# A change to a kernel

A Trainium2 kernel in raw Bass. Each change is traced through the code before it is run; then its result is given, and at the end why.

## The inputs

From the reference program:

~~~python
D_MODEL = 1024
BATCH = 1
SEQ = 512
DEPTH = 1
HEAD_DIM = 64
A_HEADS = D_MODEL // 128
B_HEADS = D_MODEL // 256
C_HEADS = D_MODEL // 256
A_DIM = A_HEADS * HEAD_DIM
B_DIM = B_HEADS * HEAD_DIM
C_DIM = C_HEADS * HEAD_DIM
D_MIX = A_DIM + B_DIM + C_DIM
IN_SPLITS = (A_DIM, A_DIM, A_DIM, A_HEADS, 2 * B_DIM, B_DIM, B_HEADS, B_HEADS, B_DIM, C_DIM, C_DIM, C_DIM, C_DIM)
IN_WIDTH = 3 * A_DIM + A_HEADS + 4 * B_DIM + 2 * B_HEADS + 4 * C_DIM
Q_BLOCK = 128
MLSTM_CHUNK = 64
HGRN_CHUNK = 16
MLSTM_CONV = 4
FFN_CONV = 3
D_FF = ((8 * D_MODEL // 3 + 255) // 256) * 256
EPS = 1e-6
ROPE_THETA = 10000.0
NORM_EPS = 1e-6
DIFF_HEADS = 4
DIFF_HEAD_DIM = 64
DIFF_V_DIM = 2 * DIFF_HEAD_DIM
DIFF_WIDTH = DIFF_HEADS * DIFF_V_DIM
DIFF_QK_COLS = DIFF_HEADS * 2 * DIFF_HEAD_DIM
MLA_HEADS = 4
MLA_NOPE = 128
MLA_ROPE = 64
MLA_V = 128
MLA_Q_RANK = 384
MLA_KV_RANK = 256
MLA_WIDTH = MLA_HEADS * MLA_V
IN_COLS = sum(SPLIT_SIZES)
_drawn_inputs = setup_inputs
def setup_inputs(seed=0):
    out = dict(first_inputs(seed))
    for name, value in second_inputs(seed + 1).items():
        if name != "x":
            out[name + "_2"] = value
    return out
def setup_inputs(seed=0):
    import zlib
    import numpy as np
    out = dict(_drawn_inputs(seed))
    spreads = {}
    factors = {'a_q_g': 5.184,
     'a_k_g': 5.099,
     'out_g': 4.174,
     'norm_ffn_g': 4.647,
     'ffn_conv_b': 4.396,
     'norm_in_2': 3.403,
     'diff_lambda_q1_2': 43.584,
     'diff_lambda_q2_2': 8.0,
     'diff_lambda_k2_2': 8.0,
     'diff_subln_2': 22.538,
     'mla_q_norm_2': 8.0,
     'mla_kv_norm_2': 8.0,
     'diff_lambda_k1_2': 8.0}
    for name, (base, spread) in spreads.items():
        noise = np.random.default_rng([zlib.crc32(name.encode()), seed]).standard_normal(out[name].shape)
        drawn = base * np.exp(spread * noise) if base else spread * noise
        out[name] = __import__('jax').numpy.asarray(drawn.astype(out[name].dtype))
    for name, factor in factors.items():
        out[name] = (out[name] * factor).astype(out[name].dtype)
    return out
~~~

## The kernel

This version passes the check below. Parts that the changes do not touch are left out, as marked.

~~~python
from contextlib import ExitStack
import numpy as np
import concourse.bass as bass
from concourse import mybir
F32 = mybir.dt.float32
F32R = mybir.dt.float32r
BF16 = mybir.dt.bfloat16
I32 = mybir.dt.int32
ACT = mybir.ActivationFunctionType
ALU = mybir.AluOpType
AX = mybir.AxisListType
P = 128
T = 512
NB = T // P
D = 1024
KD = D // P
HD = 64
AH, BH, CH = 8, 4, 4
# ... lines 19 to 31 left out
OFF_AQ, OFF_AK, OFF_AV, OFF_AF, OFF_BQK, OFF_BV, OFF_BI, OFF_BF, OFF_BO, OFF_CQ, OFF_CF, OFF_CI, OFF_CG, _ = (
    int(v) for v in np.cumsum([0, 512, 512, 512, 8, 512, 256, 4, 4, 256, 256, 256, 256, 256]))
OFF_DQ, OFF_DK, OFF_DV, OFF_DG, OFF_CQ2, OFF_CKV, OFF_KR, OFF_MG, OFF_GD, OFF_GM, _ = (
    int(v) for v in np.cumsum([0, 512, 512, 512, 512, 384, 256, 64, 512, 1024, 1024]))
# ... lines 36 to 51 left out
        at, n = CCOL[name]
# ... lines 53 to 70 left out
def two_blocks(nc, x_d, w_in_d, b_in_d, w_gate_d, w_out_d, w_up_d, w_down_d, pos_d, w_in2_d, lam_d, w_uq_d, w_ukv_d,
               w_pd_d, w_pm_d, w_out2_d, g_mix_d, g_fin_d, par_d, con_d, out_d):
    ctx = ExitStack()
    with ctx:
# ... lines 75 to 81 left out
        first_hi, first_split, w_hi_done, w_lo_done = (sem(n) for n in ("first_hi", "first_split", "w_hi_done", "w_lo_done"))
# ... lines 83 to 100 left out
        n_sq, n_acc, n_mm, n_rs, col_mm, n_hi, n_lo = (sem(n) for n in ("n_sq", "n_acc", "n_mm", "n_rs", "col_mm", "n_hi", "n_lo"))
# ... lines 102 to 106 left out
        dif_s_mm, dif_m, dif_e, dif_c, dif_t_mm, dif_pt, dif_v_mm, dif_o_free = (
            sem(n) for n in ("dif_s_mm", "dif_m", "dif_e", "dif_c", "dif_t_mm", "dif_pt", "dif_v_mm", "dif_o_free"))
        yd_sq, yd_rs, yd_n = (sem(n) for n in ("yd_sq", "yd_rs", "yd_n"))
        lat_sq, lat_rs, lat_t, lat_hi, lat_lo = (sem(n) for n in ("lat_sq", "lat_rs", "lat_t", "lat_hi", "lat_lo"))
        mla_s_mm, mla_m, mla_e, mla_t_mm, mla_pt, mla_v_mm, mla_o_free = (
            sem(n) for n in ("mla_s_mm", "mla_m", "mla_e", "mla_t_mm", "mla_pt", "mla_v_mm", "mla_o_free"))
# ... lines 113 to 117 left out
        tile_done = sem("tile_done")
# ... lines 119 to 128 left out
        identb = sb("identb", [P, P], BF16, 102.5)
        maskb = sb("maskb", [P, P], BF16, 102.75)
# ... lines 131 to 171 left out
        on = sb("on", [P, AH, HD], F32, M + 60)
# ... lines 173 to 190 left out
        dq = sb("dq", [P, 4, T], F32, M + 26)
        dk = sb("dk", [P, 4, T], F32, M + 34)
        dv = sb("dv", [P, NB, T], F32, M + 42)
# ... lines 194 to 197 left out
        PT2 = [sb(f"PT2{i}", [P, T], F32, M + 92 + 2 * i) for i in range(2)]
        kr = sb("kr", [P, T], F32, M + 96)
        cosR = sb("cosR", [P, T], F32, M + 98)
        sinR = sb("sinR", [P, T], F32, M + 100)
        P2 = [sb(f"P2{i}", [P, T], F32, M + 108 + 2 * i) for i in range(4)]
        rsl = sb("rsl", [P, T], F32, M + 98)
        zs = sqn
        on2 = sb("on2", [P, 4, P], F32, M + 22)
        sq2 = sb("sq2", [P, 4, P], F32, M + 24)
        qn = sb("qn", [P, 4, T], F32, M + 26)
        kn = sb("kn", [P, 4, T], F32, M + 34)
        mv = sb("mv", [P, NB, T], F32, M + 42)
        qr = sb("qr", [P, 2, T], F32, M + 108)
        Pm = [sb(f"Pm{i}", [P, T], F32, M + (112, 114, 106, 24)[i]) for i in range(4)]
        smg = sb("smg", [P, 4, T], F32, M + 50)
        latH = [sb(f"latH{i}", [P, T], F32R, M + (66, 68, 70, 72, 102)[i]) for i in range(5)]
        latS = [sb(f"latS{i}", [P, T], F32, M + (66, 68, 70, 72, 102)[i]) for i in range(5)]
        lat = [sb(f"lat{i}", [P, T], F32, M + (82, 84, 86, 88, 116)[i]) for i in range(5)]
        latL = [sb(f"latL{i}", [P, T], F32R, M + (82, 84, 86, 88, 116)[i]) for i in range(5)]
# ... lines 217 to 227 left out
        bank = [ctx.enter_context(nc.psum_tensor(f"bank{i}", [P, T], F32)) for i in range(6)]
# ... lines 229 to 231 left out
        def pc(name, i=0, n=1, r=slice(0, P)):
            return par[r, PCOL[name][0] + i:PCOL[name][0] + i + n]
        ident = cc("ident")
# ... lines 235 to 241 left out
        rs_col = sm(4)
# ... lines 243 to 248 left out
        nmx = sm(4)
        rsum = sm(16)
        recA, msA, rsA = sm(8), sm(8), sm(8)
        rsum2, rec2, rec4, wgt2 = sm(16), sm(2), sm(4), sm(2)
# ... lines 253 to 262 left out
        def chunk(name, *areas):
            parts, at = [], 0
            for sources in areas:
                if not isinstance(sources, list):
                    sources = [sources]
                nk, n = sources[0].shape[1], sum(src.shape[2] for src in sources)
                parts.append((at, nk, n, sources))
                at += nk * n
            assert at <= SLOT
            chunk_of[name] = len(chunks)
            chunks.append((name, parts, at))
# ... lines 274 to 276 left out
        def tile(name, of=None):
            tile_at[name] = len(tiles)
            tiles.append(name)
            if of is not None:
                last_use[chunk_of[of]] = len(tiles) - 1
# ... lines 282 to 285 left out
        k_in2 = w_in2_d.rearrange("(k p) n -> p k n", p=P)
        k_uq = w_uq_d.rearrange("(k p) (h n) -> p k h n", p=P, h=4)
# ... lines 288 to 291 left out
        order = []
        def stage(*s):
            order.append(s)
# ... lines 295 to 314 left out
        for kind, at in (("a_q", OFF_AQ), ("a_k", OFF_AK), ("a_v", OFF_AV)):
            for i in range(2):
                in_chunk(f"{kind}{i}", at + 256 * i)
        def in_tile(kind, i, of):
            if (kind, i) in tile_at:
                last_use[chunk_of[of]] = tile_at[kind, i]
            else:
                tile((kind, i), of)
            stage(kind, i)
        begun = {}
        def begin(kind, i, until):
            if (kind, i) not in begun:
                tile((kind, i))
            stage("begin", kind, i, begun.get((kind, i), 0), until)
            begun[kind, i] = until
# ... lines 330 to 335 left out
        def two_halves(kind, i, of, between=(), after=()):
# ... lines 337 to 355 left out
        for kind, i, of in (("c_i", 0, "c_i"), ("c_i", 1, "c_i"), ("b_qk", 0, "b_qk0"), ("b_qk", 1, "b_qk0"),
                            ("b_qk", 2, "b_qk1"), ("b_qk", 3, "b_qk1"), ("c_g", 0, "c_g"), ("c_g", 1, "c_g")):
# ... lines 358 to 419 left out
        for h, (kind, i, of) in enumerate([("a_q", 3, "a_q1")] + [("a_k", i, f"a_k{i // 2}") for i in range(4)]):
# ... lines 421 to 442 left out
        fox = [(qb, h) for qb in range(NB) for h in range(AH)]
        def attention(name, heads, norm, fill_at):
            n = NB * heads
            for u in range(n + 8):
                if name == "dif":
                    if u < n:
                        stage(name + "_s", u)
                elif u % 2 == 0 and u < n:
                    stage(name + "_s", u)
                    stage(name + "_s", u + 1)
                if name == "dif" and 1 <= u < n + 1:
                    stage(name + "_c", u - 1)
                if 2 <= u < n + 2:
                    stage(name + "_t", u - 2)
# ... lines 457 to 463 stand in the diff
                            tile((norm, qb))
                        stage(kind, qb)
                for f in fill_at.get(u, []):
                    if f[0] in no_tile:
                        stage(*f)
                    elif len(f) == 3 and isinstance(f[2], int):
                        begin(*f)
                    elif len(f) == 3:
                        in_tile(*f)
# ... lines 473 to 479 stand in the diff
            1: [("a_v", 2, "a_v1"), ("yb", 0), ("yb", 1), ("a_v", 1, 1)], 2: [("a_v", 1, "a_v0")], 3: [("a_v", 3, 1)],
            4: [("y_split", 0), ("a_v", 3, "a_v1")], 5: [("y_low", 0), ("y_split", 1)], 6: [("y_low", 1), ("y_split", 2)],
            7: [("y_low", 2), ("y_split", 3), ("wo_b", 0, 2)], 8: [("y_low", 3)], 9: [("wo_b", 0, 4)] + wo_b(0),
# ... lines 483 to 521 left out
                down_half(0)
        stage("hid_flush")
# ... lines 524 to 562 stand in the diff
                    if c >= 1:
                        in_tile(kind, i, of)
# ... lines 565 to 574 left out
                if c == 3:
                    stage("final", i)
# ... lines 577 to 586 stand in the diff
                c = due.pop(tile_at[s])
                order.append(("w_hi", c))
                late.append(("w_lo", c))
        assert not due and not late
        landed = []
        for c, (name, parts, n) in enumerate(chunks):
            landed.append((landed[c - 2] if c >= 2 else 0) + 16 * sum(len(sources) for _, _, _, sources in parts))
        def wait_split(engine, c):
            if c < FIRST:
# ... lines 596 to 598 left out
        def upto(name):
            return tile_at[name] + 1
        def bank_free(name):
            return ring_free[tile_at[name] % 2]
        def drains(name):
            return tile_at[name] // 2 + 1
        def at_ring(name):
            return ring[tile_at[name] % 2]
        def v3(ap, b):
            return ap.rearrange("p (a b) -> p a b", b=b)
# ... lines 609 to 612 left out
        def nrm_bank(n):
            return bank[4]
# ... lines 615 to 620 stand in the diff
        def _(sp):
# ... lines 622 to 667 left out
        def _(pe):
# ... lines 669 to 686 left out
            def channels(name, of, col, acts, nk=KD, part=0, before=None, turn=0, begun=0, until=None):
                out = at_ring(name) if begun else open_bank(name)
                wh, wl = weights(of, part)
                ah, al = acts
                pairs = [((wh[:, k, col:col + P], wl[:, k, col:col + P]), (ah[:, (k + turn) % KD, :], al[:, (k + turn) % KD, :]))
                         for k in range(begun, until or nk)]
                mm = product(out[:], pairs, before=before, first=(begun == 0), last=until is None)
                if until is None:
                    mm.then_inc(tile_done, 1)
# ... lines 696 to 711 left out
            for s in order:
# ... lines 713 to 882 left out
                elif kind == "fox_v":
# ... lines 884 to 888 left out
                    if qb % 2 == 0 and h % 4 == 0:
                        of = ("a_v", 2 * (h // 4) + qb // 2)
# ... lines 891 to 905 left out
                elif kind == "begin" and s[1] in ("a_v", "b_v", "c_i"):
                    of = f"a_v{s[2] // 2}" if s[1] == "a_v" else s[1]
                    tokens(s[1:3], of, s[2] % 2, act, begun=s[3], until=s[4])
                elif kind == "begin" and s[1] in ("b_qk", "a_q", "a_k"):
# ... lines 910 to 915 stand in the diff
                    channels(s[1:3], "gate0", P * s[2], act, before=first, turn=KD // 2, begun=s[3], until=s[4])
                elif kind == "begin":
                    _, name, j, k0, k1 = s
                    out = at_ring((name, j)) if k0 else open_bank((name, j))
# ... lines 920 to 950 left out
                elif kind in ("gate", "up"):
                    def first(k):
                        pe.wait_ge(n_lo, KD // 2 + k + 1)
                    channels(s, f"{kind}{s[1] // 2}", P * (s[1] % 2), act, before=first if s == ("gate", 0) else None, turn=KD // 2,
                             begun=begun.get(s, 0))
                elif kind == "down":
                    half, j = s[1:]
                    k0, nk = half * FHALF[0], FHALF[half]
                    def first(k):
                        pe.wait_ge(hid_lo, k0 + k + 1)
                    out = open_bank(s)
                    wh, wl = weights(f"down{half}{j}")
                    product(out[:], [((wh[:, k, :], wl[:, k, :]), (hidH[:, (k0 + k) % HSLOT, :], hidL[:, (k0 + k) % HSLOT, :]))
# ... lines 964 to 978 stand in the diff
                    pe.wait_ge(lat_sq, which[-1] + 1)
# ... lines 980 to 982 left out
                elif kind in ("qn", "qr", "kn"):
                    i = s[1]
                    if i == 0:
                        pe.wait_ge(lat_lo, 5 if kind == "kn" else 3)
# ... lines 987 to 996 left out
                    first = 3 if kind == "kn" else 0
                    product(out[:], [(w, (latH[first + k][:], latL[first + k][:])) for k, w in enumerate(st)]).then_inc(tile_done, 1)
                elif kind == "mv":
# ... lines 1000 to 1002 left out
                    of = [w.rearrange("p k (h n) -> p k h n", h=4) for w in (wh, wl)]
# ... lines 1004 to 1006 left out
                elif kind == "dif_s":
                    u = s[1]
                    qb, h = dif[u]
                    n = (qb + 1) * P
                    if u == 0:
# ... lines 1012 to 1023 stand in the diff
                    pe.wait_ge(dif_c, u + 1)
# ... lines 1025 to 1031 stand in the diff
                    qb, h = dif[u]
                    name = kind[:3]
                    vals = dv if name == "dif" else mv
# ... lines 1035 to 1046 stand in the diff
                    qb = s[1]
# ... lines 1048 to 1052 left out
                elif kind == "mla_s":
# ... lines 1054 to 1056 left out
                    if u == 0:
                        for b in range(2, 4):
                            pe.wait_ge(bank_free(("mv", b)), drains(("mv", b)))
                        pe.wait_ge(rope_done, 11)
                    if u % 2 == 1:
                        continue
# ... lines 1063 to 1074 stand in the diff
                    pe.wait_ge(mla_e, u + 1)
# ... lines 1076 to 1082 stand in the diff
                    if i == 0:
                        pe.wait_ge(o_lo, NB if kind == "pd" else 2 * NB)
                    at = 0 if kind == "pd" else 4
                    channels(s, f"pj{i // 2}", P * (i % 2), (oH[:, at:at + 4, :], oL[:, at:at + 4, :]), nk=4, part=0 if kind == "pd" else 1)
                elif kind == "out":
# ... lines 1088 to 1090 left out
                    def first(k):
                        pe.wait_ge(m_lo, k + 1)
                    for e in range(2):
# ... lines 1094 to 1096 left out
                        product(to, [((mH[:, k, t], mL[:, k, t]), (wh[:, k, :], wl[:, k, :])) for k in range(KD)], last=False,
                                before=first if (c, i, e) == (0, 0, 0) else None)
# ... lines 1099 to 1102 left out
        def _(act):
            steps = [0]
            def step():
                steps[0] += 1
# ... lines 1107 to 1118 stand in the diff
                if kind == "w_hi":
                    c = s[1]
# ... lines 1121 to 1123 left out
                    A(whi[c % 3][:, 0:n], raw[c % 2][:, 0:n], ACT.Identity).then_inc(w_hi_done, 1)
# ... lines 1125 to 1247 left out
                elif kind == "y_split":
                    i = s[1]
                    src = (bo if i < 2 else cg)[:, i % 2, :]
# ... lines 1251 to 1260 left out
                elif kind == "n_sq":
                    i, j = s[1:]
                    src = ("wo_a", j) if i == 0 else ("down", 1, j)
                    act.wait_ge(bank_free(src), drains(src))
                    before = (KD - 1) * i + max(j - 2, 0)
                    if before >= 1:
                        act.wait_ge(n_acc, before)
                    A(sacc[:] if j == 0 else sqn[j % 2][:], xT[:, j, :], ACT.Square).then_inc(n_sq, 1)
                elif kind == "n_split":
                    i, j = s[1:]
                    if i == 0 and j == KD // 2:
                        act.wait_ge(tile_done, upto(("wo_a", KD - 1)))
# ... lines 1273 to 1278 stand in the diff
                    A(rsn[:], rsn[:], ACT.Exp, scale=-0.5).then_inc(n_rs, 1)
                elif kind == "up":
                    i = s[1]
                    act.wait_ge(conv_g, i + 1)
                    A(cvg[i % 2][:], cvg[i % 2][:], ACT.Silu).then_inc(silu_ready, 1)
                    if i >= 1:
                        act.wait_ge(hidden, i)
                        A(hidH[:, (i - 1) % HSLOT, :], hid[(i - 1) % 2][:], ACT.Identity).then_inc(hid_hi, 1)
# ... lines 1287 to 1296 left out
                elif kind in ("dq", "dk", "qr", "kr"):
                    n = {"dq": 0, "dk": 4, "kr": 8, "qr": 9}[kind] + s[1]
                    act.wait_ge(tile_done, upto(s))
                    if n >= 2:
                        act.wait_ge(rope_done, n - 1)
                    z, o = zs[n % 2], at_ring(s)
                    for g in range(4):
                        f = g ^ 1
# ... lines 1305 to 1314 stand in the diff
                    n = (qb + 1) * P
# ... lines 1316 to 1318 left out
                    for m in range(2):
                        act.wait_ge(dif_m, 2 * u + m + 1)
                        if m == 0:
                            if u >= 2:
# ... lines 1323 to 1329 stand in the diff
                    n = (dif[u][0] + 1) * P
# ... lines 1331 to 1337 stand in the diff
                    for h in range(4):
                        A(sq2[:, h, :], on2[:, h, :], ACT.Square, accum_out=ms2[:, h:h + 1]).then_inc(yd_sq, 1)
                    act.wait_ge(yd_sq, 4 * qb + 4)
                    A(ms2, ms2, ACT.Ln, bias=cc("eps"), scale=1.0 / P).then_inc(act_step, 1)
                    act.wait_ge(act_step, step())
                    A(rs2, ms2, ACT.Exp, scale=-0.5).then_inc(yd_rs, 1)
# ... lines 1344 to 1351 left out
                        act.wait_ge(tile_done, upto(("mv", 3)))
# ... lines 1353 to 1357 left out
                elif kind == "lat_norm":
                    i = s[1]
                    act.wait_ge(tile_done, upto(s))
                    if i == 0:
                        act.wait_ge(rope_done, 9)
                    else:
                        act.wait_ge(lat_t, 3)
                    A(rsl[:], at_ring(s)[:], ACT.Ln, bias=cc("eps"), scale=1.0 / (384, 256)[i]).then_inc(bank_free(s), 1)
# ... lines 1366 to 1382 stand in the diff
                    n = (qb + 1) * P
# ... lines 1384 to 1390 stand in the diff
                    of = (kind[:2], i)
                    act.wait_ge(bank_free(of), drains(of))
# ... lines 1393 to 1427 left out
        def _(dve):
            steps = [0]
# ... lines 1430 to 1432 left out
            TT, TS, STT, CP = dve.tensor_tensor, dve.tensor_scalar, dve.scalar_tensor_tensor, dve.tensor_copy
            def wide(ap, n):
                return ap.unsqueeze(2).broadcast_to([ap.shape[0], ap.shape[1], n])
            def low(hi, full, dst):
                return TT(dst, full, hi.bitcast(F32), ALU.subtract)
            dve.memset(zeros[:], 0.0).then_inc(zeros_ready, 1)
            for s in order:
# ... lines 1440 to 1798 left out
                elif kind == "rope_tables":
# ... lines 1800 to 1808 left out
                    for which in range(2):
# ... lines 1810 to 1821 left out
                        src = angT
                        for part in parts:
                            STT(dst[:], turn[:], -part, src[:], ALU.mult, ALU.add).then_inc(dve_step, 1)
                            dve.wait_ge(dve_step, step())
                            src = dst
# ... lines 1827 to 1836 left out
                    for m in range(2):
                        TT(lamm[:, m, :], lv[:, m, 0, :], lv[:, m, 1, :], ALU.mult).then_inc(dve_step, 1)
                        dve.wait_ge(dve_step, step())
                        dve.tensor_reduce(lams[:, m:m + 1], lamm[:, m, :], AX.X, ALU.add).then_inc(lam_s, 1)
                    dve.wait_ge(lam_e, 1)
                    TT(nlam, lame[:, 1:2], lame[:, 0:1], ALU.subtract).then_inc(dve_step, 1)
                    dve.wait_ge(dve_step, step())
# ... lines 1844 to 1850 stand in the diff
                    if n == 0:
# ... lines 1852 to 1856 left out
                    c, sn = (cosT, sinT) if kind == "qr" else (cosR, sinR)
                    dve.wait_ge(rope_z, n + 1)
                    STT(dst, at_ring(s)[:], sc, c[:], ALU.mult, ALU.mult).then_inc(bank_free(s), 1)
                    STT(zs[n % 2][:], zs[n % 2][:], sc, sn[:], ALU.mult, ALU.mult).then_inc(dve_step, 1)
# ... lines 1861 to 1866 stand in the diff
                    dve.wait_ge(dve_step, step())
                elif kind == "dv":
                    i = s[1]
                    half, e = i // 2, i % 2
                    dve.wait_ge(tile_done, upto(s))
# ... lines 1872 to 1880 left out
                elif kind in ("gd", "gm"):
                    i = s[1]
                    dve.wait_ge(tile_done, upto(s))
                    if i >= 2:
                        dve.wait_ge(gated_d if kind == "gd" else gated_m, i - 1)
                    TT((sgd if kind == "gd" else sgm)[i % 2][:], at_ring(s)[:], rsn[:], ALU.mult).then_inc(bank_free(s), 1)
                elif kind == "dif_s":
                    u = s[1]
                    qb, h = dif[u]
# ... lines 1890 to 1896 stand in the diff
                    qb, h = dif[u]
                    n = (qb + 1) * P
                    dve.wait_ge(dif_e, 2 * u + 2)
# ... lines 1900 to 1905 left out
                    a, b = P2[2 * (u % 2)], P2[2 * (u % 2) + 1]
                    STT(a[:, 0:n], b[:, 0:n], w, a[:, 0:n], ALU.mult, ALU.add).then_inc(dif_c, 1)
                elif kind == "mla_s":
                    u = s[1]
# ... lines 1910 to 1916 stand in the diff
                    n = (qb + 1) * P
# ... lines 1918 to 1924 stand in the diff
                    o_free, v_mm = (dif_o_free, dif_v_mm) if own else (mla_o_free, mla_v_mm)
                    dve.wait_ge(v_mm, 4 * (qb + 1))
                    at = (8 if own else 4) * (qb % 2)
                    dve.reciprocal(rec4, rsum2[:, at:at + 4]).then_inc(dve_step, 1)
# ... lines 1929 to 1935 stand in the diff
                elif kind in ("yd", "ym"):
                    qb = s[1]
                    dve.wait_ge(tile_done, upto(s))
# ... lines 1939 to 1941 left out
                    if kind == "yd":
                        STT(yt2[:], v3(at_ring(s)[:], P), gsub, gate[:, :, t], ALU.mult, ALU.mult).then_inc(bank_free(s), 1)
                    else:
                        TT(yt2[:], v3(at_ring(s)[:], P), gate[:, :, t], ALU.mult).then_inc(bank_free(s), 1)
                elif kind in ("yd_l", "ym_l"):
# ... lines 1947 to 1949 left out
                    first = 0 if kind == "yd_l" else 4
                    dve.wait_ge(o_hi, n + 1)
# ... lines 1952 to 1965 stand in the diff
                    dve.wait_ge(gd_on if kind == "pd" else gm_on, i + 1)
                    dst = (mt if kind == "pd" else mt2)[i % 2]
                    src = (sgd if kind == "pd" else sgm)[i % 2]
# ... lines 1969 to 2006 left out
def kernel(**inputs):
# ... lines 2008 to 2015 left out
        at, n = PCOL[name]
# ... lines 2017 to 2020 left out
    for name, at, n in (("b_aq", OFF_AQ, 512), ("b_ak", OFF_AK, 512), ("b_bqk", OFF_BQK, 512), ("b_bo", OFF_BO, 256),
                        ("b_cq", OFF_CQ, 256), ("b_cf", OFF_CF, 256), ("b_cg", OFF_CG, 256)):
# ... lines 2023 to 2033 left out
    for row, at, n in ((0, OFF_AF, AH), (32, OFF_BI, BH), (64, OFF_BF, BH)):
# ... lines 2035 to 2044 left out
    for name, v in send:
        v = _np.ascontiguousarray(v)
        arrays[f"in_{name}"] = v
        args.append(nc.dram_tensor(f"in_{name}", v.shape, _mybir.dt.from_np(v.dtype), kind="ExternalInput").ap())
    args.append(nc.dram_tensor("out_0", (T, D), F32, kind="ExternalOutput").ap())
# ... lines 2050 to 2052 left out
~~~

## The check

Each version is built for the chip and then run in the instruction-level simulator with its race detector on. The run must end, and the outputs must be finite and agree with the reference within bounds. A version can fail by a data race, a semaphore race, a deadlock, NaN or inf, wrong values, a read of memory that it has not written, or a refusal by the build. The simulator fills memory that was never written with NaN and refuses most reads of bytes that still belong to an earlier tile.

## Change 1, to the kernel above

~~~diff
--- before.py
+++ after.py
@@ -457,7 +457,7 @@
                 if 3 <= u < n + 3:
                     stage(name + "_v", u - 3)
                 steps = {"ya": ("ya_n", "ya_v", "ya_s", "ya", "ya_l"), "yd": ("yd_n", "yd_s", "yd", "yd_l"), "ym": ("ym_n", "ym", "ym_l")}[norm]
-                for late, kind in enumerate(steps, 4):
+                for late, kind in enumerate(steps, 4 if name == "fox" else 3):
                     qb = (u - late) // heads
                     if (u - late) % heads == heads - 1 and 0 <= qb < NB:
                         if kind == norm:
@@ -473,7 +473,7 @@
                     else:
                         tile(f)
                         stage(*f)
-        no_tile = ("y_split", "y_low", "gate_act", "lat_t")
+        no_tile = ("y_split", "y_low", "gate_act", "lat_t", "lat_l", "qr_rot", "hold_lo", "lo")
         def wo_b(*js):
             return [("wo_b", j, f"wo_b{j // 4}") for j in js]
         attention("fox", AH, "ya", {
@@ -524,39 +524,76 @@
         down_half(1)
         def in2_chunk(name, *areas):
             chunk(name, *[[k_in2[:, :, at:at + n] for at, n in area] for area in areas])
-        for kind, at in (("dq", OFF_DQ), ("dk", OFF_DK), ("dv", OFF_DV)):
+        for kind, at in (("dq", OFF_DQ), ("dk", OFF_DK)):
             for c in range(2):
                 in2_chunk(f"{kind}{c}", [(at + 256 * c, 256)])
-            for i in range(4):
-                in_tile(kind, i, f"{kind}{i // 2}")
-                if (kind, i) == ("dq", 0):
-                    stage("n_sum", 1)
-                if (kind, i) == ("dk", 3):
-                    stage("rs_col")
-        for c in range(2):
-            in2_chunk(f"dg{c}", [(OFF_DG + 256 * c, 256)])
+        in2_chunk("cq1", [(OFF_CQ2 + 256, P)], [(OFF_KR, 64)] * 2)
         in2_chunk("cq0", [(OFF_CQ2, 256)])
-        in2_chunk("cq1", [(OFF_CQ2 + 256, P)], [(OFF_KR, 64)] * 2)
         in2_chunk("ckv", [(OFF_CKV, 256)])
+        for kind, at in (("dv", OFF_DV), ("dg", OFF_DG)):
+            for c in range(2):
+                in2_chunk(f"{kind}{c}", [(at + 256 * c, 256)])
+        in2_chunk("gd0", [(OFF_GD, 256)])
+        chunk("uqr", [k_uq[:, :, h, 128:192] for h in range(4)])
         chunk("uqn", *[k_uq[:, :, h, 0:128] for h in range(4)])
-        chunk("uqr", [k_uq[:, :, h, 128:192] for h in range(4)])
         chunk("ukv", k_ukv)
         for c in range(2):
             in2_chunk(f"mg{c}", [(OFF_MG + 256 * c, 256)])
         dif = mla = [(qb, h) for qb in range(NB) for h in range(4)]
-        lats = [("lat", i, ("cq0", "cq0", "cq1", "ckv", "ckv")[i]) for i in range(5)]
+        LAT_OF = ("cq0", "cq0", "cq1", "ckv", "ckv")
+        begin("dq", 0, 6)
+        begin("dq", 1, 3)
+        stage("n_sum", 1)
+        begin("dq", 1, 6)
+        for i in range(4):
+            in_tile("dq", i, f"dq{i // 2}")
+        for i in range(4):
+            in_tile("dk", i, f"dk{i // 2}")
+        stage("rs_col")
+        in_tile("kr", 0, "cq1")
+        for i in (2, 0, 1, 3, 4):
+            in_tile("lat", i, LAT_OF[i])
+            if i == 3:
+                tile(("lat_norm", 0))
+                stage("lat_norm", 0)
+        for n in range(3):
+            stage("lat_t", n)
+        in_tile("dv", 0, "dv0")
+        tile(("lat_norm", 1))
+        stage("lat_norm", 1)
+        for n in range(3):
+            stage("lat_l", n)
+        in_tile("dv", 1, "dv0")
+        for n in range(3, 5):
+            stage("lat_t", n)
+        in_tile("dv", 2, "dv1")
+        for n in range(3, 5):
+            stage("lat_l", n)
+        in_tile("dv", 3, "dv1")
+        def half_of(kind, i):
+            return (kind, i, KD // 2)
+        def rest_of(kind, i):
+            of = {"kr": "cq1", "qn": "uqn", "qr": "uqr", "kn": "ukv", "mv": "ukv"}.get(kind, f"{kind}{i // 2}")
+            return (kind, i, LAT_OF[i] if kind == "lat" else of)
         attention("dif", 4, "yd", {
-            0: [("dg", 0, "dg0")], 1: [("dg", 1, "dg0")], 2: [("dg", 2, "dg1")], 3: [("dg", 3, "dg1"), ("gate_act", "dg")],
-            4: lats[0:1], 5: lats[1:2], 7: lats[2:3], 8: [("kr", 0, "cq1")], 9: [("lat_norm", 0)], 10: lats[3:4], 11: [("lat_t", 0)],
-            12: lats[4:5], 13: [("lat_norm", 1)],
-            18: [("lat_t", 1)] + [("qn", i, "uqn") for i in range(4)], 19: [("qr", 0, "uqr"), ("qr", 1, "uqr")],
-            20: [("kn", i, "ukv") for i in range(4)], 21: [("mv", i, "ukv") for i in range(4)],
-            22: [("mg", i, f"mg{i // 2}") for i in range(4)]})
+            0: [half_of("dg", 0), rest_of("dg", 0)], 1: [half_of("dg", 1)], 2: [rest_of("dg", 1)], 3: [half_of("dg", 2)],
+            4: [rest_of("dg", 2)], 5: [half_of("dg", 3)], 6: [rest_of("dg", 3), ("gate_act", "dg")], 7: [half_of("gd", 0)],
+            8: [rest_of("gd", 0)], 9: [half_of("gd", 1)], 11: [("hold_lo", True), rest_of("gd", 1)],
+            15: [rest_of("qn", 0)], 16: [rest_of("qr", 0), ("lo",)], 17: [rest_of("qn", 1), ("qr_rot", 0)], 18: [rest_of("qr", 1), rest_of("qn", 2), ("qr_rot", 1)],
+            19: [rest_of("qn", 3)], 20: [rest_of("kn", 0), rest_of("kn", 1)],
+            21: [rest_of("kn", 2), ("lo",), rest_of("kn", 3)], 22: [rest_of("mv", 0), rest_of("mv", 1), ("lo",), ("hold_lo", False)]})
+        for i in range(4):
+            in_tile("mg", i, f"mg{i // 2}")
+            if i < 2:
+                in_tile("mv", 2 + i, "ukv")
+        stage("gate_act", "mg")
         for c in range(4):
-            chunk(f"gd{c}", k_in2[:, :, OFF_GD + 256 * c:OFF_GD + 256 * c + 256])
-            chunk(f"gm{c}", k_in2[:, :, OFF_GM + 256 * c:OFF_GM + 256 * c + 256])
+            if c >= 1:
+                in2_chunk(f"gd{c}", [(OFF_GD + 256 * c, 256)])
+            in2_chunk(f"gm{c}", [(OFF_GM + 256 * c, 256)])
             chunk(f"pj{c}", k_pd[:, :, 256 * c:256 * c + 256], k_pm[:, :, 256 * c:256 * c + 256])
-        attention("mla", 4, "ym", {2: [("gate_act", "mg"), ("gd", 0, "gd0")], 7: [("gd", 1, "gd0")], 12: [("gm", 0, "gm0")], 19: [("gm", 1, "gm0")]})
+        attention("mla", 4, "ym", {
+            0: [rest_of("gm", 0)], 2: [half_of("gm", 1)], 4: [rest_of("gm", 1)]})
         for c in range(4):
             for kind, of in (("gd", f"gd{c}"), ("gm", f"gm{c}")):
                 for i in (2 * c, 2 * c + 1):
@@ -577,10 +614,17 @@
         planned, order = order, []
         due = {last_use[c - FIRST]: c for c in range(FIRST, len(chunks))}
         late = []
+        held = False
         for s in planned:
+            if s[0] == "hold_lo":
+                held = s[1]
+                continue
+            if s[0] == "lo":
+                order.append(late.pop(0))
+                continue
             order.append(s)
             drained = s[0] != "begin" and s in tile_at
-            if drained:
+            if drained and not held:
                 order += late
                 late = []
             if drained and tile_at[s] in due:
@@ -615,6 +659,12 @@
         SEG = (0, 512, 896, 1152)
         def score(b):
             return (bank[1][:, 0:T], bank[2][:, 0:T - P], bank[5][:, 0:T - 2 * P], bank[5][:, T - 2 * P:T - P])[b]
+        def map_bank(u, m):
+            return bank[(0, 1, 3)[(2 * u + m) % 3]]
+        def mla_bank(u):
+            return bank[u % 2]
+        def out_bank(name, qb):
+            return bank[4 if name == "dif" else 3 + qb % 2]
         HG = {("u", p, b): p * NB + b for p in range(2) for b in range(NB)}
         block = ctx.enter_context(nc.Block())
         @block.sync
@@ -910,6 +960,15 @@
                     channels(s[1:3], f"{s[1]}{s[2] // 2}", P * (s[2] % 2), act, begun=s[3], until=s[4])
                 elif kind == "begin" and s[1] in ("c_f", "c_q", "c_g", "b_o", "gates"):
                     channels(s[1:3], f"c_f{s[2]}" if s[1] == "c_f" else s[1], 0 if s[1] == "c_f" else P * s[2], act, begun=s[3], until=s[4])
+                elif kind == "begin" and s[1] in ("dq", "dg", "mg", "gd", "gm"):
+                    def first(k):
+                        pe.wait_ge(n_lo, KD + s[3] + k + 1)
+                    channels(s[1:3], f"{s[1]}{s[2] // 2}", P * (s[2] % 2), act, before=first if s[1] == "dq" else None,
+                             begun=s[3], until=s[4])
+                elif kind == "begin" and s[1] == "kr":
+                    channels(s[1:3], "cq1", 0, act, part=1, begun=s[3], until=s[4])
+                elif kind == "begin" and s[1] == "lat":
+                    channels(s[1:3], LAT_OF[s[2]], (0, P, 0, 0, P)[s[2]], act, begun=s[3], until=s[4])
                 elif kind == "begin" and s[1] == "gate":
                     def first(k):
                         pe.wait_ge(n_lo, k + 1)
@@ -964,15 +1023,15 @@
                                      for k in range(nk)], before=first if j == 0 else None).then_inc(tile_done, 1)
                 elif kind in ("dq", "dk", "dg", "mg", "gd", "gm"):
                     def first(k):
-                        pe.wait_ge(n_lo, KD + k + 1)
-                    channels(s, f"{kind}{s[1] // 2}", P * (s[1] % 2), act, before=first if s == ("dq", 0) else None)
+                        pe.wait_ge(n_lo, KD + 6 + k + 1)
+                    channels(s, f"{kind}{s[1] // 2}", P * (s[1] % 2), act, before=first if s == ("dq", 0) else None, begun=begun.get(s, 0))
                 elif kind == "dv":
                     tokens(s, f"dv{s[1] // 2}", s[1] % 2, act)
                 elif kind == "lat":
                     i = s[1]
-                    channels(s, ("cq0", "cq0", "cq1", "ckv", "ckv")[i], (0, P, 0, 0, P)[i], act)
+                    channels(s, LAT_OF[i], (0, P, 0, 0, P)[i], act, begun=begun.get(s, 0))
                 elif kind == "kr":
-                    channels(s, "cq1", 0, act, part=1)
+                    channels(s, "cq1", 0, act, part=1, begun=begun.get(s, 0))
                 elif kind == "lat_norm":
                     which = ((0, 1, 2), (3, 4))[s[1]]
                     out = open_bank(s)
@@ -1012,12 +1071,12 @@
                         pe.wait_ge(rope_done, 8)
                         pe.wait_ge(n_rs, 2)
                     if u >= 1:
-                        pe.wait_ge(dif_e, 2 * u)
+                        pe.wait_ge(dif_e, 2 * u - 1)
                     for m in range(2):
                         r = slice(64 * m, 64 * m + 64)
-                        pe.matmul(bank[m][:, 0:n], dq[r, h, qb * P:qb * P + P], dk[r, h, 0:n], start=True, stop=False)
+                        pe.matmul(map_bank(u, m)[:, 0:n], dq[r, h, qb * P:qb * P + P], dk[r, h, 0:n], start=True, stop=False)
                     for m in range(2):
-                        pe.matmul(bank[m][:, qb * P:n], identb[:], maskb[:], start=False, stop=True).then_inc(dif_s_mm, 1)
+                        pe.matmul(map_bank(u, m)[:, qb * P:n], identb[:], maskb[:], start=False, stop=True).then_inc(dif_s_mm, 1)
                 elif kind == "dif_t":
                     u = s[1]
                     qb, h = dif[u]
@@ -1025,7 +1084,7 @@
                     if u >= 2:
                         pe.wait_ge(dif_pt, u - 1)
                     for b in range(qb + 1):
-                        mm = pe.transpose(bank[2 + u % 2][:, b * P:b * P + P], P2[2 * (u % 2)][:, b * P:b * P + P], ident)
+                        mm = pe.transpose(bank[(2, 5)[u % 2]][:, b * P:b * P + P], P2[2 * (u % 2)][:, b * P:b * P + P], ident)
                     mm.then_inc(dif_t_mm, 1)
                 elif kind in ("dif_v", "mla_v"):
                     u = s[1]
@@ -1035,12 +1094,16 @@
                     pt, o_free, v_mm = (dif_pt, dif_o_free, dif_v_mm) if name == "dif" else (mla_pt, mla_o_free, mla_v_mm)
                     pe.wait_ge(pt, u + 1)
                     if h == 0:
-                        if qb >= 2:
-                            pe.wait_ge(o_free, qb - 1)
+                        if name == "mla":
+                            pe.wait_ge(dif_o_free, NB)
+                            if qb >= 2:
+                                pe.wait_ge(o_free, qb - 1)
+                        elif qb >= 1:
+                            pe.wait_ge(o_free, qb)
                     if u == 0 and name == "dif":
                         pe.wait_ge(bank_free(("dv", 3)), drains(("dv", 3)))
                     for b in range(qb + 1):
-                        mm = pe.matmul(bank[4 + qb % 2][:, P * h:P * h + P], PT2[u % 2][:, b * P:b * P + P],
+                        mm = pe.matmul(out_bank(name, qb)[:, P * h:P * h + P], PT2[u % 2][:, b * P:b * P + P],
                                        vals[:, b, P * h:P * h + P], start=(b == 0), stop=(b == qb))
                     mm.then_inc(v_mm, 1)
                 elif kind in ("yd", "ym"):
@@ -1063,12 +1126,12 @@
                     if u >= 2:
                         pe.wait_ge(mla_e, u)
                     for e in range(2):
-                        pe.matmul(bank[e][:, 0:n], qn[:, h + e, qb * P:qb * P + P], kn[:, h + e, 0:n], start=True, stop=False)
+                        pe.matmul(mla_bank(u + e)[:, 0:n], qn[:, h + e, qb * P:qb * P + P], kn[:, h + e, 0:n], start=True, stop=False)
                     for e in range(2):
                         r = slice(64 * e, 64 * e + 64)
-                        pe.matmul(bank[e][:, 0:n], qr[r, h // 2, qb * P:qb * P + P], kr[r, 0:n], start=False, stop=False)
+                        pe.matmul(mla_bank(u + e)[:, 0:n], qr[r, h // 2, qb * P:qb * P + P], kr[r, 0:n], start=False, stop=False)
                     for e in range(2):
-                        pe.matmul(bank[e][:, qb * P:n], identb[:], maskb[:], start=False, stop=True).then_inc(mla_s_mm, 1)
+                        pe.matmul(mla_bank(u + e)[:, qb * P:n], identb[:], maskb[:], start=False, stop=True).then_inc(mla_s_mm, 1)
                 elif kind == "mla_t":
                     u = s[1]
                     qb, h = mla[u]
@@ -1076,7 +1139,7 @@
                     if u >= 2:
                         pe.wait_ge(mla_pt, u - 1)
                     for b in range(qb + 1):
-                        mm = pe.transpose(bank[2 + u % 2][:, b * P:b * P + P], Pm[u % 4][:, b * P:b * P + P], ident)
+                        mm = pe.transpose(bank[(2, 5)[u % 2]][:, b * P:b * P + P], Pm[u % 4][:, b * P:b * P + P], ident)
                     mm.then_inc(mla_t_mm, 1)
                 elif kind in ("pd", "pm"):
                     i = s[1]
@@ -1107,12 +1170,14 @@
                 return steps[0]
             loaded = ["natural_log_exp_and_others"]
             act.preload_act_table_set(loaded[0])
-            def A(out, src, func, **more):
+            def table(func):
                 home = {ACT.Exp: "natural_log_exp_and_others", ACT.Ln: "natural_log_exp_and_others", ACT.Silu: "silu_and_others",
                         ACT.Sin: "silu_and_others", ACT.Sigmoid: "sigmoid_and_others"}.get(func)
                 if home is not None and home != loaded[0]:
                     loaded[0] = home
                     act.preload_act_table_set(home)
+            def A(out, src, func, **more):
+                table(func)
                 return act.activation(out, src, func, **more)
             for s in order:
                 kind = s[0]
@@ -1273,6 +1338,7 @@
                     A(hH[:, nslot(i, j), :], xT[:, j, :], ACT.Identity, scale=pc(("g_ffn", "g_in2")[i], j)).then_inc(n_hi, 1)
                 elif kind == "n_sum":
                     i = s[1]
+                    table(ACT.Ln)
                     act.wait_ge(n_mm, i + 1)
                     A(rsn[:], bank[0][:], ACT.Ln, bias=cc("eps"), scale=1.0 / D).then_inc(act_step, 1)
                     act.wait_ge(act_step, step())
@@ -1305,10 +1371,12 @@
                         ins = A(z[32 * g:32 * g + 32, :], o[32 * f:32 * f + 32, :], ACT.Identity)
                     ins.then_inc(rope_z, 1)
                 elif kind == "gate_act":
+                    table(ACT.Silu)
                     for i in range(4):
                         act.wait_ge(bank_free((s[1], i)), drains((s[1], i)))
                     gate = (sdg if s[1] == "dg" else smg)[:]
                     A(gate, gate, ACT.Silu).then_inc(gate_on, 1)
+                    table(ACT.Exp)
                 elif kind == "dif_s":
                     u = s[1]
                     qb, h = dif[u]
@@ -1323,7 +1391,7 @@
                                 act.wait_ge(dif_t_mm, u - 1)
                             if u >= 2:
                                 act.wait_ge(dif_c, u - 1)
-                        A(P2[2 * (u % 2) + m][:, 0:n], bank[m][:, 0:n], ACT.Exp, bias=nmx[:, 2 * (u % 2) + m:2 * (u % 2) + m + 1],
+                        A(P2[2 * (u % 2) + m][:, 0:n], map_bank(u, m)[:, 0:n], ACT.Exp, bias=nmx[:, 2 * (u % 2) + m:2 * (u % 2) + m + 1],
                           accum_out=rsum2[:, 8 * (qb % 2) + 4 * m + h:8 * (qb % 2) + 4 * m + h + 1]).then_inc(dif_e, 1)
                 elif kind == "dif_t":
                     u = s[1]
@@ -1331,7 +1399,7 @@
                     act.wait_ge(dif_t_mm, u + 1)
                     if u >= 2:
                         act.wait_ge(dif_v_mm, u - 1)
-                    A(PT2[u % 2][:, 0:n], bank[2 + u % 2][:, 0:n], ACT.Identity).then_inc(dif_pt, 1)
+                    A(PT2[u % 2][:, 0:n], bank[(2, 5)[u % 2]][:, 0:n], ACT.Identity).then_inc(dif_pt, 1)
                 elif kind == "yd_n":
                     qb = s[1]
                     act.wait_ge(dif_o_free, qb + 1)
@@ -1366,17 +1434,13 @@
                     act.wait_ge(bank_free(s), drains(s))
                     A(rsl[:], rsl[:], ACT.Exp, scale=-0.5).then_inc(lat_rs, 1)
                 elif kind == "lat_t":
-                    i = s[1]
-                    for n in ((0, 1, 2), (3, 4))[i]:
-                        act.wait_ge(lat_t, n + 1)
-                        A(latH[n][:], lat[n][:], ACT.Identity).then_inc(lat_hi, 1)
+                    n = s[1]
+                    act.wait_ge(lat_t, n + 1)
+                    A(latH[n][:], lat[n][:], ACT.Identity).then_inc(lat_hi, 1)
                 elif kind in ("qn", "kn"):
                     act.wait_ge(tile_done, upto(s))
                     A((qn if kind == "qn" else kn)[:, s[1], :], at_ring(s)[:], ACT.Identity,
                       scale=MLA_SCALE if kind == "qn" else 1.0).then_inc(bank_free(s), 1)
-                elif kind == "mv":
-                    act.wait_ge(tile_done, upto(s))
-                    A(mv[:, s[1], :], at_ring(s)[:], ACT.Identity).then_inc(bank_free(s), 1)
                 elif kind == "mla_s":
                     u = s[1]
                     qb, h = mla[u]
@@ -1384,7 +1448,7 @@
                     act.wait_ge(mla_m, u + 1)
                     if u >= 4:
                         act.wait_ge(mla_t_mm, u - 3)
-                    A(Pm[u % 4][:, 0:n], bank[u % 2][:, 0:n], ACT.Exp, bias=nmx[:, u % 4:u % 4 + 1],
+                    A(Pm[u % 4][:, 0:n], mla_bank(u)[:, 0:n], ACT.Exp, bias=nmx[:, u % 4:u % 4 + 1],
                       accum_out=rsum2[:, 4 * (qb % 2) + h:4 * (qb % 2) + h + 1]).then_inc(mla_e, 1)
                 elif kind in ("gd_act", "gm_act"):
                     i = s[1]
@@ -1844,7 +1908,9 @@
                     TS(nlam, nlam, -LAMBDA_INIT, None, ALU.add).then_inc(lam_done, 1)
                     dve.wait_ge(lam_done, 1)
                     dve.wait_ge(cos_ready, 1)
-                elif kind in ("dq", "dk", "qr", "kr"):
+                elif kind in ("dq", "dk", "qr_rot", "kr"):
+                    kind = kind[:2]
+                    s = (kind, s[1])
                     n = {"dq": 0, "dk": 4, "kr": 8, "qr": 9}[kind] + s[1]
                     sc = {"dq": HD ** -0.5, "dk": 1.0, "qr": MLA_SCALE, "kr": 1.0}[kind]
                     dst = kr[:] if kind == "kr" else {"dq": dq, "dk": dk, "qr": qr}[kind][:, s[1], :]
@@ -1861,6 +1927,9 @@
                     dve.wait_ge(dve_step, step())
                     dve.wait_ge(bank_free(s), drains(s))
                     TT(dst, dst, zs[n % 2][:], ALU.add).then_inc(rope_done, 1)
+                elif kind == "mv":
+                    dve.wait_ge(tile_done, upto(s))
+                    CP(mv[:, s[1], :], at_ring(s)[:]).then_inc(bank_free(s), 1)
                 elif kind == "rs_col":
                     dve.wait_ge(col_mm, 1)
                     CP(rs_col, bank[5][:, 0:NB]).then_inc(dve_step, 1)
@@ -1890,7 +1959,7 @@
                     n = (qb + 1) * P
                     for m in range(2):
                         dve.wait_ge(dif_s_mm, 2 * u + m + 1)
-                        dve.tensor_reduce(nmx[:, 2 * (u % 2) + m:2 * (u % 2) + m + 1], bank[m][:, 0:n], AX.X, ALU.max,
+                        dve.tensor_reduce(nmx[:, 2 * (u % 2) + m:2 * (u % 2) + m + 1], map_bank(u, m)[:, 0:n], AX.X, ALU.max,
                                           negate=True).then_inc(dif_m, 1)
                 elif kind == "dif_c":
                     u = s[1]
@@ -1910,7 +1979,7 @@
                     qb, h = mla[u]
                     n = (qb + 1) * P
                     dve.wait_ge(mla_s_mm, u + 1)
-                    dve.tensor_reduce(nmx[:, u % 4:u % 4 + 1], bank[u % 2][:, 0:n], AX.X, ALU.max, negate=True).then_inc(mla_m, 1)
+                    dve.tensor_reduce(nmx[:, u % 4:u % 4 + 1], mla_bank(u)[:, 0:n], AX.X, ALU.max, negate=True).then_inc(mla_m, 1)
                 elif kind == "mla_t":
                     u = s[1]
                     qb, h = mla[u]
@@ -1918,7 +1987,7 @@
                     dve.wait_ge(mla_t_mm, u + 1)
                     if u >= 2:
                         dve.wait_ge(mla_v_mm, u - 1)
-                    CP(PT2[u % 2][:, 0:n], bank[2 + u % 2][:, 0:n]).then_inc(mla_pt, 1)
+                    CP(PT2[u % 2][:, 0:n], bank[(2, 5)[u % 2]][:, 0:n]).then_inc(mla_pt, 1)
                 elif kind in ("yd_n", "ym_n"):
                     qb = s[1]
                     own = kind == "yd_n"
@@ -1929,7 +1998,7 @@
                     dve.wait_ge(dve_step, step())
                     if qb >= 1 or not own:
                         dve.wait_ge(tile_done, upto(("yd" if own else "ym", qb - 1) if qb >= 1 else ("yd", NB - 1)))
-                    TT(on2[:], v3(bank[4 + qb % 2][:], P), wide(rec4, P), ALU.mult).then_inc(o_free, 1)
+                    TT(on2[:], v3(out_bank("dif" if own else "mla", qb)[:], P), wide(rec4, P), ALU.mult).then_inc(o_free, 1)
                 elif kind == "yd_s":
                     dve.wait_ge(yd_rs, s[1] + 1)
                     TT(on2[:], on2[:], wide(rs2, P), ALU.mult).then_inc(yd_n, 1)
@@ -1952,14 +2021,14 @@
                     low(oH[:, first:first + 4, t], yt2[:], oL[:, first:first + 4, t]).then_inc(o_lo, 1)
                     dve.wait_ge(o_lo, n + 1)
                 elif kind == "lat_t":
-                    i = s[1]
-                    dve.wait_ge(lat_rs, i + 1)
-                    for n in ((0, 1, 2), (3, 4))[i]:
-                        g = pc("g_cq2", n) if i == 0 else pc("g_ckv", n - 3)
-                        STT(lat[n][:], lat[n][:], g, rsl[:], ALU.mult, ALU.mult).then_inc(lat_t, 1)
-                    for n in ((0, 1, 2), (3, 4))[i]:
-                        dve.wait_ge(lat_hi, n + 1)
-                        low(latH[n][:], lat[n][:], latL[n][:]).then_inc(lat_lo, 1)
+                    n = s[1]
+                    dve.wait_ge(lat_rs, 1 if n < 3 else 2)
+                    g = pc("g_cq2", n) if n < 3 else pc("g_ckv", n - 3)
+                    STT(lat[n][:], lat[n][:], g, rsl[:], ALU.mult, ALU.mult).then_inc(lat_t, 1)
+                elif kind == "lat_l":
+                    n = s[1]
+                    dve.wait_ge(lat_hi, n + 1)
+                    low(latH[n][:], lat[n][:], latL[n][:]).then_inc(lat_lo, 1)
                 elif kind in ("pd", "pm"):
                     i = s[1]
                     dve.wait_ge(tile_done, upto(s))
~~~

### Trace

1. Diff in order, facts only.
   - The `yd`/`ym` steps start at offset 3. `no_tile` gains `lat_l`, `qr_rot`, `hold_lo`, `lo`.
   - The projections and chunks are reordered: dq0, dq1, dk0, dk1, cq1, cq0, ckv, dv0, dv1, dg0, dg1, gd0, uqr, uqn, ukv, mg0, mg1, gm0, pj0, gd1, and so on. The `mg` and `mv` tiles are interleaved.
   - `hold_lo`/`lo` steer the `w_lo` stages.
   - Maps use banks 0, 1, 3; transposes 2, 5; dif output 4; mla output 3 and 4.
   - PE gets `begin` paths for dq, dg, mg, gd, gm, kr, lat, and n_lo thresholds.
   - ACT gets `table()` and a per-n `lat_t`; `mv` drains move to DVE. DVE gets `qr_rot`, `lat_l` and a per-n `lat_t`.

2. `map_bank`. Unit u uses indices 2u and 2u+1 modulo 3, whose banks were last used by 2u-3 and 2u-2. `pe.wait_ge(dif_e, 2 * u - 1)` covers exponentials 0..2u-2. At u=1, index 2 is bank 3 and index 3 is bank 0, whose reader is index 0; the wait of 1 suffices. At u=15, indices 30 and 31 need 27 and 28 done, and the wait is 29. Closed.

3. Output banks. For dif, all qb share bank 4. dif_v of unit 4(qb+1) is staged at iteration 4qb+7, `yd_n` of qb at 4qb+6, and `pe.wait_ge(o_free, qb)` orders them. For mla, qb=0 in bank 3 and qb=1 in bank 4 wait for `dif_o_free, NB`, which follows all 16 dif_v and so all exponentials. For qb=2, `o_free` of 1 orders the reuse of bank 3. Banks 2 and 5 reuse after `dif_pt`/`mla_pt` of u-1. Bank 5 also held `rs_col`; DVE read it before any `dif_c`, for which dif_t waits.

4. SBUF aliases. qn lies over dq at M+26: tile (qn,0) is issued at iteration 15 after dif_s 15, and matmuls complete in program order by the Trainium skill's TensorE page, so its `tile_done` covers the dq reads. qr lies over P2[0] and P2[1] at M+108: tile (qr,0) at iteration 16 follows dif_t 14, the last reader of P2[0]. mv lies over dv: mv 0 at iteration 22 follows dif_v 15 at 18. rsl lies over cosR: `act.wait_ge(rope_done, 9)` with kr staged first. The place of `sgd` is in left-out lines, and its earlier write cannot be checked.

5. Does the order 2, 0, 1 of lat upset `lat_sq`? The norm waits for 3 after exactly those three squares, then for 5. latH is written after `lat_t`, which follows `lat_rs` and the norm's matmul. `lat_l` waits for lat_hi n+1. The lat drain lines are left out.

6. n_lo for dq. `begin dq 0` covers k 0..5 with waits 9..14; the final part with `begun=6` waits 15 and 16. dq 1 follows. Correct.

7. gd 0 is begun at iteration 7 as tile g, yd 0 is tile g+1 at iteration 8, and gd 0 finishes afterwards. DVE's wait for yd 0 is g+2, which PE reaches by going on to gd 0 without needing DVE's drain of yd 0. No cycle. qr_rot 0 precedes qr 1, and qr_rot 1 precedes qn 3, so the ring drains are available.

8. Weight splits. `due = {last_use[c - FIRST]: c ...}`; whi rotates as `c % 3`, so FIRST is taken as 3. Let uqr be chunk U: uqn U+1, ukv U+2, mg0 U+3, mg1 U+4, gm0 U+5, pj0 U+6, gd1 U+7. Then:
   - ukv follows gd 1 at iteration 11; its low part is held, and the `lo` of iteration 16 pops it.
   - mg0 follows qr 1 (18), mg1 follows qn 3 (19); the `lo` stages of 21 and 22 pop them. `late` is empty at release.
   - gm0 is due at the last use of ukv, tile (mv,3).
   - pj0 is due at the last use of chunk mg0, tile (mg,1).

9. Which of the last two comes first? The loop does `in_tile("mg", i, ...)` and then, for i<2, `in_tile("mv", 2 + i, "ukv")`: mg 0, mv 2, mg 1, mv 3, mg 2, mg 3. So mg 1 comes before mv 3. The produced order is: mg 1, w_hi pj0, mv 3, w_lo pj0, w_hi gm0, mg 2, w_lo gm0. Chunk U+6 is split before U+5. The assertion `assert not due and not late` does not look at order. In the old order all four kn and mv tiles preceded mg, so the sequence was monotone.

10. Does that hang? ACT's w_hi pj0 needs its raw data. raw slots are `c % 2`; pj0 reuses mg1's slot, whose w_lo is at iteration 22, so it can land. If DVE's w_lo pj0 waits for a count covering both highs, ACT reaches w_hi gm0 once mv 3 finishes on PE, which DVE has not blocked. It moves on.

11. What do the counters say? `w_hi_done` and `w_lo_done` are single counters (`A(whi[c % 3]...).then_inc(w_hi_done, 1)`), so a wait for chunk c is likely a count in chunk order. The SP waits and `wait_split` body are left out. With such counts, completion of w_lo pj0 brings w_lo_done to the value that stands for gm0. The load of gd1 (U+7) goes into raw[(U+5)%2], the raw bytes of gm0, and is released by that value. Yet w_lo gm0, which reads those raw bytes, comes later on DVE, after mg 2. The DMA write of gd1 and the DVE read of gm0's raw bytes are unordered.

12. The same holds on PE: the gm 0 tile of mla iteration 0 would take its low-weight permission from pj0's increment. Its ring bank needs only mg 2's drain, and w_lo gm0 stands after that drain on DVE, so the low-weight read is also not ordered by that count.

13. Weighing. Banks, aliases and thresholds close. The split order inversion of gm0 and pj0 is fixed by the program order, and the counting semaphores cannot tell the two chunks apart. Both increments come from one engine in order, so the symptom is unordered access to the raw or low-weight buffer rather than a semaphore race. Stale numbers would only follow from it. The forecast is a data race; the unseen wait lines are the remaining doubt.

Verdict before the run: it fails with a data race (chance of passing: 14 in 100).

### Result

The version failed with a data race.

~~~text
RaceCondition: Single-core race (core 0)
READ(w_raw1_50) without proper synchronization with prior op WRITE(w_raw1_50) that updates raw_in1 to 672, but this READ only waited on raw_in1 >= 656. The prior op is SDMA packets on HWDGE queue of SP (qSPDynamicHW) engines 0,1,2,3,4,5,6,7,8,9,10,11,12,13,14,15 (#100 on engine 0).
Prior Instruction I-387 :  SP DMACopy wait:S[w_lo_done]>=73 out=[dt.float32@w_raw1_50_set:[[2048, 128], [256, 8], [1, 256]]] in=[dt.float32@in_w_in2_set+3520:[[5312, 128], [679936, 8], [1, 256]]] queue=qSPDynamicHW mode=Copy oob_is_err=True cce_op=AluOpType.bypass single_packet=False ant_dge_precooked=True  update:S[raw_in1]+=16
Current Instruction I-10112 : DVE TensorTensor wait:S[w_hi_done]>=73 out=[dt.float32r@w_lo0_54_set:[[2048, 128], [1, 2048]]] in=[dt.float32@w_raw1_50_set:[[2048, 128], [1, 2048]], dt.float32@w_hi0_51_set:[[2048, 128], [1, 2048]]] op=AluOpType.subtract  update:S[w_lo_done]++1
~~~

## Trying a fix

Steps 9 and 11 found it: the I-387 DMA, offset 3520, is gd1 and its w_lo_done>=73 means gm0 split. pj0's low half supplied that count; I-10112 is gm0's late read of w_raw1_50. Staging each mv before mg makes splits follow chunk order.

~~~diff
--- before.py
+++ after.py
@@ -584,7 +584,7 @@
             21: [rest_of("kn", 2), ("lo",), rest_of("kn", 3)], 22: [rest_of("mv", 0), rest_of("mv", 1), ("lo",), ("hold_lo", False)]})
         for i in range(4):
-            in_tile("mg", i, f"mg{i // 2}")
             if i < 2:
                 in_tile("mv", 2 + i, "ukv")
+            in_tile("mg", i, f"mg{i // 2}")
         stage("gate_act", "mg")
         for c in range(4):
~~~

The order becomes mv 2, mg 0, mv 3, w_hi gm0, mg 1, w_lo gm0, w_hi pj0, mg 2, w_lo pj0, so each count names its own chunk. The ring parity of mv 2 and mv 3 changes, but both still share one bank, and opening mg 0 waits for mv 1's drain. The remaining risk is a later fault in the second attention, such as the unprinted places of sgd and sgm. A pass is likelier than not. Chance of passing: 76 in 100.

The patched version passed the check.

The run confirms that placing mv before mg in each round ends the reported race and that nothing else shows in the simulator; it was not run on a chip. The patch cures the fault: mv 3 now precedes mg 1, and the alternation stays. It gives up only the place of mg 0 ahead of mv 2 and of mg 1 ahead of mv 3. That opening mg 0 waits for mv 1's drain rests on the left-out body of `open_bank`. `assert not due and not late` still ignores split order and could be extended.

## Why change 1 failed

The rule comes from the code: splits are produced in order of last use but counted by one running counter, which cannot tell chunks apart, and waited for by chunk-order counts, so they must run in chunk order. Before the change every mv was staged before mg, which kept that order.

A chip would be harmed too: only the semaphore wait orders the DMA with DVE, so the low part may be computed from gd1's bytes. Not run.

The trace in hindsight. The forecast of the trace was right. Step 9 decided it by listing pj0's split before gm0's, and step 11 named the same load, buffer and DVE read as the message. Steps 8, 11 and 12 rested on left-out lines: `FIRST` taken as 3, and the SP and `wait_split` waits as chunk-order counts. The counts in the message support that reading. Step 12's second fault, PE reading gm0's low weights on pj0's count, is not shown by the message; the patched version removes it through the same reordering. Step 4's doubt about where `sgd` lies is settled only for the simulator, by the patched version.

To carry over. When tiles are reordered in a kernel whose weight splits are scheduled by last use but signalled by one running counter and waited for by chunk-order counts, list the resulting split order and check that it still ascends by chunk for both the high and the low parts.
